# A change to a kernel

A Trainium2 kernel in raw Bass. Each change is traced through the code before it is run; then its result is given, and at the end why.

## The inputs

From the reference program:

~~~python
D_MODEL = 1024
BATCH = 1
SEQ = 256
DEPTH = 2
N_HEADS = 16
HEAD_DIM = D_MODEL // N_HEADS
N_MIXERS = 2
GRID_W = 64
NA_ROWS = 8
NA_COLS = 16
DIL_GROUPS = ((128, 1), (512, 4), (2048, 16))
N_GROUPS = len(DIL_GROUPS)
BAND_BLOCK = 128
D_FF = -(-8 * D_MODEL // (3 * 256)) * 256
RMS_EPS = 1e-6
NEG_INF = -1e30
N_A_LAYERS = (DEPTH + 1) // 2
N_B_LAYERS = DEPTH // 2
DEPTH_2 = 1
CTX_LEN = 256
N_MOD = 6
ADA_SCALE = 0.5
LN_EPS = 1e-5
DN_ALPHA = (2 * DEPTH_2) ** 0.25
DN_BETA = (8 * DEPTH_2) ** -0.25
SSD_HEADS = 8
SSD_HEAD_DIM = 64
SSD_INNER = SSD_HEADS * SSD_HEAD_DIM
SSD_GROUPS = 2
SSD_STATE = 128
SSD_CONV = 3
SSD_CHUNK = 128
SSD_XBC = SSD_INNER + 2 * SSD_GROUPS * SSD_STATE
RWKV_HEADS = 4
RWKV_HEAD_DIM = 64
RWKV_WIDTH = RWKV_HEADS * RWKV_HEAD_DIM
RWKV_DECAY_LORA = 64
RWKV_ICLR_LORA = 64
RWKV_GATE_LORA = 128
RWKV_COLS = 3 * RWKV_WIDTH + 2 * RWKV_DECAY_LORA + 2 * RWKV_ICLR_LORA + RWKV_GATE_LORA
RWKV_LNX_EPS = 64e-5
GLA_HEADS = 4
GLA_KEY_DIM = 32
def setup_inputs(seed=0):
    out = dict(first_inputs(seed))
    for name, value in second_inputs(seed + 1).items():
        if name != "x":
            out[name + "_2"] = value
    return out
def setup_inputs(seed=0):
    import zlib
    import numpy as np
    out = dict(_drawn_inputs(seed))
    spreads = {}
    factors = {'ctx_2': 16.051,
     'c_ctx_2': 5.481,
     'ada_b_2': 2.754,
     'ssd_conv_b_2': 56.67,
     'ssd_dt_bias_2': 37.24,
     'ssd_a_log_2': 30.752,
     'ssd_d_2': 170.854,
     'ssd_norm_w_2': 45.488,
     'rwkv_mu_2': 3.347,
     'rwkv_w0_2': 11.426,
     'rwkv_w2_2': 58.982,
     'rwkv_a0_2': 8.0,
     'rwkv_a2_2': 7.732,
     'rwkv_kk_2': 200.0,
     'rwkv_ka_2': 6.956,
     'rwkv_rk_2': 5.953,
     'rwkv_lnx_w_2': 200.0,
     'rwkv_lnx_b_2': 200.0,
     'gla_gu_2': 17.46,
     'gla_gb_2': 24.003,
     'gla_norm_w_2': 200.0,
     'ln2_b_2': 2.804}
    for name, (base, spread) in spreads.items():
        noise = np.random.default_rng([zlib.crc32(name.encode()), seed]).standard_normal(out[name].shape)
        drawn = base * np.exp(spread * noise) if base else spread * noise
        out[name] = jnp.asarray(drawn.astype(out[name].dtype))
    for name, factor in factors.items():
        out[name] = (out[name] * factor).astype(out[name].dtype)
    return out
~~~

## The kernel

This version passes the check below. Parts that the changes do not touch are left out, as marked.

~~~python
from contextlib import ExitStack
import numpy as np
import concourse.bass as bass
from concourse import mybir
F32 = mybir.dt.float32
F32R = mybir.dt.float32r
I32 = mybir.dt.int32
BF16 = mybir.dt.bfloat16
ALU = mybir.AluOpType
ACT = mybir.ActivationFunctionType
X = mybir.AxisListType.X
P = 128
D = 1024
KC = D // P
SEQ = 256
# ... lines 16 to 19 left out
HEADS = 16
# ... lines 21 to 25 left out
GROUPS = 3
# ... lines 27 to 116 left out
def constants():
# ... lines 118 to 120 left out
    f["ident"] = (p == i)
# ... lines 122 to 193 left out
    return names, {"cst": np.concatenate(parts, 1), "lev_masks": masks, "tri_masks": fm, "rk_masks": blocks,
                   "neg_dist": nd.reshape(P, -1), "na_window": win}
def program(nc, d, out, names):
# ... lines 197 to 208 left out
    psum = ctx.enter_context(nc.psum_tensor("psum", [P, 8, 512], F32))
# ... lines 210 to 229 left out
    def bank(b, n=512, off=0):
        return psum[:, b, off:off + n]
# ... lines 232 to 235 left out
    cst = alloc(sum(n for _, n in names.values()))
    x_tok = alloc(NT, D)
    def C(name):
        o, n = names[name]
        return cst[:, o:o + n]
    ident = C("ident")
# ... lines 242 to 269 left out
    hid_hi_f, hid_hi = both("hid_hi", hid_at, 2, 2 * SEQ)
# ... lines 271 to 427 left out
    def rms_turn_pe(pe, first, between=None):
        k = norm_n["pe"]
        norm_n["pe"] += 1
        if k > RMS_NORMS:
            pe.wait_ge(S("norm_T"), KC * k)
        for t in range(NT):
            if t and between:
                between()
            pe.wait_ge(S("norm_rows"), NT * k + t + 1)
            rows = xn[:, t, :].rearrange("p (i c) -> p c i", c=KC)
            for q in range(4):
                for c in (2 * q, 2 * q + 1):
                    ins = pe.transpose(turned_bank(first, c)[:, t * P:(t + 1) * P], rows[:, c, :], ident)
                if t == NT - 1:
                    ins.then_inc(S("norm_turned"), 1)
    def fill_pe(pe, out, lhs, rhs, n):
        for _ in range(n):
            pe.matmul(out, lhs, rhs, start=True, stop=True, skip_group_check=True)
    def fill_x_pe(pe, b, n):
        fill_pe(pe, bank(b), x_hi[:, 0, 0:P], x_hi[:, 0:2, :].rearrange("p c s -> p (c s)"), n)
    def turn_pe(pe, rows, done):
        for q in range(4):
            for c in (2 * q, 2 * q + 1):
                for t in range(NT):
                    ins = pe.transpose(bank(q, P, (c % 2) * SEQ + t * P),
                                       rows[:, t, :].rearrange("p (i c) -> p c i", c=KC)[:, c, :], ident)
# ... lines 454 to 511 left out
    def experts_pe(pe, tag, n, late=None):
# ... lines 513 to 530 left out
        def down(e, m, i, parity, first, last):
            w = split_item(m, i, 2, D)
            pe.wait_ge(S("ex_hid"), e + (eb + 1))
            for t, f in ([(0, 0), (0, 1), (1, 0), (1, 1)] if last else [(0, 0), (1, 0), (0, 1), (1, 1)]):
                tok = slice(f * SEQ + t * P, f * SEQ + (t + 1) * P)
                for h in range(2):
                    ins = split_product(pe, bank(4 + 2 * t + h), (hid_hi[:, parity, tok], hid_lo[:, parity, tok]),
# ... lines 538 to 579 left out
    def experts_dve(dve, tag, n, base, beside=None, late=None):
# ... lines 581 to 584 left out
        def one(e, used, parity):
# ... lines 586 to 590 left out
            dve.tensor_copy(hid_hi[:, parity, :], gate_act).then_inc(S("ex_chain"), 1)
# ... lines 592 to 626 left out
    dil_qk = [[alloc(GROUPS, 2, SEQ) for _ in range(2)] for _ in range(2)]
    dil_v = [alloc(GROUPS, NT, SEQ) for _ in range(2)]
# ... lines 629 to 644 left out
    DIL_WO = DIL_QKV + 12 * GROUPS
# ... lines 646 to 651 left out
    PAIRS2 = HEADS
# ... lines 653 to 657 left out
    def na_pe(pe):
# ... lines 659 to 681 left out
        def turn(q):
            if q == PAIRS2 - 1:
                fill_pe(pe, bank(6), kT[:, 0, 0:P], kT[:, 0:2, :].rearrange("p c s -> p (c s)"), 3)
# ... lines 685 to 687 left out
            for x in range(2):
                for kc in range(2):
                    ins = pe.transpose(bank(4, P, (2 * x + kc) * P), na_p[:, q % 2, x, kc * P:(kc + 1) * P], ident)
# ... lines 691 to 703 left out
        for s in NA_SLOTS:
# ... lines 705 to 716 left out
            for q in range(PAIRS2):
# ... lines 718 to 728 left out
    def na_act(act):
# ... lines 730 to 743 left out
        for s in NA_SLOTS:
# ... lines 745 to 752 left out
            for q in range(PAIRS2):
# ... lines 754 to 757 left out
            if half == 1 and m < len(NA_ITEMS):
# ... lines 759 to 761 left out
                elif m == 5:
                    act.wait_ge(S("na_bias_in"), 16 * 5)
                    act.dma_start(cst[:, P:], d["cst"][:, P:]).then_inc(S("na_bias_in"), 16)
# ... lines 765 to 768 left out
    def na_dve(dve):
# ... lines 770 to 789 left out
        for s in NA_SLOTS:
# ... lines 791 to 794 left out
            for q in range(PAIRS2):
# ... lines 796 to 812 left out
    DIL_ITEMS = [(hb, g, kind) for hb, kinds in ((0, (0, 1)), (0, (2,)), (1, (0, 1)), (1, (2,)), (2, (0, 1)), (3, (0, 1)),
                                                 (2, (2,)), (3, (2,))) for g in range(GROUPS) for kind in kinds]
    DIL_AT = {item: n for n, item in enumerate(DIL_ITEMS)}
    START = [12, 16, 21, 25, 30, 34, 39, 43, 48, 51, 54, 57, 60, 63, 66, 69]
    VALUES = [max(s + 5, 2 * DIL_AT[q // 4, GROUPS - 1, 2] + 2 + q % 4) for q, s in enumerate(START[:12])] + [72, 72, 73, 74]
    SLOTS2 = range(VALUES[-1] + 1)
    def dil_item(hb, g, kind):
        return DIL_AT[hb, g, kind]
    def dil_pe(pe):
# ... lines 822 to 832 left out
                    for c in range(KC):
                        ins = split_product(pe, o, (xw_hi[:, c, :], xw_lo[:, c, :]), [a[:, c, :] for a in w], c == 0,
                                            c == KC - 1)
                    return ins
            for c in range(KC):
                if n + half == 0:
                    x_part(pe, "dil", c)
                if kind < 2:
                    lhs, rhs = [a[:, c, hs] for a in w], (x_hi[:, c, :], x_lo[:, c, :])
                else:
                    lhs, rhs = (x_hi[:, c, hs], x_lo[:, c, hs]), [a[:, c, :] for a in w]
                ins = split_product(pe, o, lhs, rhs, c == 0, c == KC - 1)
            return ins
        def scores(q):
            hb, hp, t = heads2(q)
            moved(pe, 12 + dil_item(hb, GROUPS - 1, 0))
            moved(pe, 12 + dil_item(hb, GROUPS - 1, 1))
            if q >= 2:
                pe.wait_ge(*at("dil_biased", 2 * q - 2))
            qt, kt = dil_qk[hb % 2]
            for x in range(2):
                r = slice(HD * x, HD * x + HD)
                pe.matmul(bank(2 * (q % 2) + x, SEQ), qt[r, 0, hp, t * P:(t + 1) * P], kt[r, 0, hp, :], start=True, stop=True)
            for k in range(2):
                for y in range(2):
                    for x in range(2):
                        r, o = slice(HD * x, HD * x + HD), (x + y) % 2
                        own = slice(t * P + HD * o, t * P + HD * o + HD)
                        g = 1 + (k + o) % 2
                        ins = pe.matmul(psum[HD * o:HD * o + HD, 2 * (q % 2) + x, SEQ + HD * k:SEQ + HD * k + HD],
                                        qt[r, g, hp, own], kt[r, g, hp, own], start=True, stop=True)
            ins.then_inc(S("dil_scores"), 1)
        def turn(q, x, read):
            u = 2 * q + x
            if u == 0:
                fill_x_pe(pe, 5, 6)
            pe.wait_ge(*at("dil_scaled", u + 1))
            if q:
                pe.wait_ge(*at("dil_pT", u - 1))
            if x and read:
                pe.wait_ge(*at("dil_o", read))
            for j in range(3):
                ins = pe.transpose(bank(4 + x, P, j * P), dil_p[:, x, j * P:(j + 1) * P], ident)
            ins.then_inc(S("dil_turned"), 1)
        def values(q, turns):
            hb, hp, t = heads2(q)
            pe.wait_ge(*at("dil_pT", turns))
            if q:
                pe.wait_ge(*at("dil_o", q))
            moved(pe, 12 + dil_item(hb, GROUPS - 1, 2))
            v = dil_v[hb % 2]
            for j in range(4):
                for x in range(2):
                    e = slice(2 * HD * hp + HD * x, 2 * HD * hp + HD * x + HD)
                    if j < 2:
                        cols_, lhs = slice(0, P), v[:, 0, j, e]
                        rhs = dil_pT[:, q % DIL_RING, x, j * P:(j + 1) * P]
                    else:
                        cols_, lhs = slice(HD * (j - 2), HD * (j - 1)), v[:, j - 1, t, e]
                        rhs = dil_pT[:, q % DIL_RING, x, SEQ + HD * (j - 2):SEQ + HD * (j - 1)]
# ... lines 893 to 898 stand in the diff
                if half == 0:
                    w = take_split(pe, KC, 256)
                    pe.wait_ge(S(f"qkv_moved{n % 2}"), (12 + n) // 2)
                ins = product(n, half, w)
                if half == 1:
                    ins.then_inc(S("item_used"), 1)
            for q in range(PAIRS2):
                if s == VALUES[q]:
                    values(q, sum(s > a + 3 for a in START) + sum(s > a + 4 for a in START))
            for q in range(PAIRS2):
                if s == START[q] + 3:
                    turn(q, 0, 0)
                elif s == START[q] + 4:
                    turn(q, 1, sum(v <= s for v in VALUES))
                elif s == START[q]:
                    scores(q)
    def dil_move(eng, n):
        hb, g, kind = DIL_ITEMS[n]
        m = 12 + n
        eng.wait_ge(S("item_used"), DIL_QKV + n + 1)
        if hb >= 2:
            eng.wait_ge(*at("dil_pv" if kind == 2 else "dil_scores", 4 * (hb - 1)))
        src = bank(6 + m % 2).rearrange("p (a b) -> p a b", a=2)
        if kind < 2:
            yield dil_qk[hb % 2][kind][:, g], src, HD ** -0.5 if kind == 0 else 1.0
        elif g == 0:
            yield dil_v[hb % 2][:, 0], src, 1.0
        elif g == 1:
            for o in range(2):
                rows = slice(HD * o, HD * o + HD)
                yield dil_v[hb % 2][rows, 1 + o], src[rows], 1.0
        else:
            yield dil_v[hb % 2][0:HD, 2], src[0:HD], 1.0
            for t in range(NT):
                yield dil_v[hb % 2][HD:P, 1, t], src[HD:P, 1 - t], 1.0
    def dil_act(act):
        def exp(q, x):
            u = 2 * q + x
            act.wait_ge(*at("dil_max", u + 1))
            if u >= 2:
                act.wait_ge(*at("dil_turned", u - 1))
            act.activation(dil_p[:, x, :], dil_s[:, x, :], ACT.Exp, bias=dil_max[:, u:u + 1],
                           accum_out=dil_sum[:, u:u + 1]).then_inc(S("dil_exp"), 1)
        def turned(q, x):
            act.wait_ge(*at("dil_turned", 2 * q + x + 1))
            if q >= DIL_RING:
                act.wait_ge(*at("dil_pv", q - DIL_RING + 1))
            act.activation(dil_pT[:, q % DIL_RING, x, :], bank(4 + x, DIL_W), ACT.Copy).then_inc(S("dil_pT"), 1)
        for s in SLOTS2:
            n, half = divmod(s, 2)
            if half == 1 and n < len(DIL_ITEMS) and n % 2 == 0:
                for dst, src, f in dil_move(act, n):
                    ins = act.activation(dst, src, ACT.Copy, scale=f)
                ins.then_inc(S("qkv_moved0"), 1)
            for q in range(PAIRS2):
                if s == VALUES[q]:
                    hb, hp, t = heads2(q)
                    act.wait_ge(*at("dil_pv", q + 1))
                    act.activation(by_residue(oT[:, 2 * hb + hp, :])[:, 2 * t:2 * t + 2],
                                   bank(5, P, DIL_W).rearrange("p (r i) -> p r i", r=2), ACT.Copy).then_inc(S("dil_o"), 1)
            for q in range(PAIRS2):
# ... lines 960 to 968 left out
    def dil_dve(dve):
# ... lines 970 to 988 left out
        for s in SLOTS2:
            n, half = divmod(s, 2)
            if half == 1 and n < len(DIL_ITEMS) and n % 2 == 1:
                for dst, src, f in dil_move(dve, n):
                    ins = dve.tensor_scalar(dst, src, f, None, ALU.mult)
                ins.then_inc(S("qkv_moved1"), 1)
            for q in range(PAIRS2):
                if s == START[q] + 2:
                    scaled(q, 0)
                    scaled(q, 1)
                elif s == START[q]:
                    biased(q, 0)
                    biased(q, 1)
            if half == 1 and n < len(DIL_ITEMS):
                lo_dve(dve, DIL_QKV + n + HI)
    def o_split_act(act, done, counts, item):
        for k, cs in enumerate((slice(0, 6), slice(6, 8))):
            act.wait_ge(*at(done, counts[k]))
            act.wait_ge(S("item_used"), item)
            act.activation(x_hi[:, cs, :], oT[:, cs, :], ACT.Copy).then_inc(S("x_hi"), 1)
        for n in range(3, 4 + EARLY):
            hi_act(act, item + n)
    def o_split_dve(dve, key, item):
        for k, cs in enumerate((slice(0, 6), slice(6, 8))):
            dve.wait_ge(S("x_hi"), HI_NO[key] + k + 1)
            dve.tensor_tensor(x_lo[:, cs, :], oT[:, cs, :], x_hi_f[:, cs, :], ALU.subtract).then_inc(S("x_split"), 1)
        for n in range(3, 4 + EARLY):
            lo_dve(dve, item + n)
    def gain_load(act, src, k):
        act.dma_start(gain_b, src.to_broadcast([P, D])).then_inc(S("gain_b"), 16)
    def g_row(name, layer):
        return d[name][layer:layer + 1, :]
    def block1_sp(sp):
        sp.wait_ge(S("x_in"), 16)
        W = d["na_w_qkv"][0]
        for hb, kind in NA_ITEMS:
            load(sp, cols(W, 256 * (4 * kind + hb)), KC, 256)
        for i in range(4):
            load(sp, d["na_w_o"][0].rearrange("(c p) n -> p c n", p=P)[:, :, 256 * i:256 * i + 256], KC, 256)
        ffn_sp(sp, 0)
        W = d["dil_w_qkv"][0]
        for n, (hb, g, kind) in enumerate(DIL_ITEMS):
            load(sp, cols(W, 256 * (12 * g + 4 * kind + hb)), KC, 256)
            if 6 <= n < 6 + FILLS:
                fill_sp(sp, n - 6)
        for i in range(4):
            load(sp, d["dil_w_o"][0].rearrange("(c p) n -> p c n", p=P)[:, :, 256 * i:256 * i + 256], KC, 256)
        ffn_sp(sp, 1)
    def fill_sp(sp, e):
        sp.dma_start(y_rows[256 * e:256 * e + 256, :], d["exp_w1_2"][0, e].rearrange("(r a) n -> r (a n)", a=4)
                     ).then_inc(S("y_filled"), 16)
    def ffn_sp(sp, layer):
        def up(e):
            return [d[n][layer].rearrange("(p c) n -> p c n", p=P)[:, :, bass.ds(e * FF_TILE, FF_TILE)]
                    for n in ("ffn_w_gate", "ffn_w_up")]
        def down(e):
            return d["ffn_w_down"][layer].rearrange("(e p c) n -> e p c n", p=P, c=2)[bass.ds(e, 1)].rearrange(
                "e p c n -> (e p) c n")
        experts_sp(sp, N_FF, up, down)
    def block1_pe(pe):
        pe.wait_ge(S("consts"), 16 * 3)
        rms_turn_pe(pe, 6)
# ... lines 1051 to 1066 stand in the diff
        act.dma_start(x_tok, d["x"][0].rearrange("(t p) c -> p t c", p=P)).then_inc(S("x_in"), 16)
        for k, n in enumerate(("norm_mix_pre", "norm_ffn_pre")):
            act.dma_start(gains[:, 2 * k:2 * k + 2, :], d[n].rearrange("l (p c) -> p l c", p=P)).then_inc(S("consts"), 16)
        act.dma_start(ident, d["cst"][:, 0:P]).then_inc(S("consts"), 16)
        act.wait_ge(S("eps_set"), 3)
        root_table(act)
        rms_root_act(act)
        act.wait_ge(S("consts"), 16 * 3)
        hi_act(act, NA_QKV)
        rms_hi_act(act, gains[:, 0, :], 6)
        hi_act(act, NA_QKV + 1)
        act.dma_start(na_window, d["na_window"]).then_inc(S("na_bias_in"), 16)
        bias_load(act, 0)
        hi_act(act, NA_QKV + EARLY)
        na_act(act)
        o_split_act(act, "na_o", (6, 8), NA_WO)
        residual_act(act, NA_WO + 4)
        rms_root_act(act)
        gain_load(act, g_row("norm_ffn_post", 0), 1)
        rms_hi_act(act, gains[:, 2, :], 0)
        mod1_act(act)
        experts_act(act, "ff0", N_FF, FF0)
        for n in range(EARLY):
            hi_act(act, DIL_QKV + n)
        residual_act(act, DIL_QKV)
        rms_root_act(act)
        for t in range(NT):
            src = d["neg_dist"][:, t * DIL_W:(t + 1) * DIL_W]
            act.dma_start(neg_dist[t], src).then_inc(S("stage_in"), 16)
        gain_load(act, g_row("norm_mix_post", 1), 2)
        rms_hi_act(act, gains[:, 1, :], 6, True)
        hi_act(act, DIL_QKV + EARLY)
        dil_act(act)
        o_split_act(act, "dil_o", (12, 16), DIL_WO)
        residual_act(act, DIL_WO + 4)
        rms_root_act(act)
        gain_load(act, g_row("norm_ffn_post", 1), 3)
        rms_hi_act(act, gains[:, 3, :], 0)
        block2_loads(act)
        experts_act(act, "ff1", N_FF, FF1, ctx_root_act)
        act.wait_ge(S("mod_in"), 16 * 8)
        residual_act(act, MOD)
    def block1_dve(dve):
        dve.memset(rms_eps, RMS_EPS).then_inc(S("eps_set"), 1)
        dve.memset(ln_eps, LN_EPS).then_inc(S("eps_set"), 1)
        dve.memset(lnx_eps, RWKV_LNX_EPS).then_inc(S("eps_set"), 1)
        rms_rows_dve(dve)
        dve.wait_ge(S("consts"), 16 * 3)
        lo_dve(dve, NA_QKV)
        rms_lo_dve(dve, gains[:, 0, :], 6)
        for n in range(1, EARLY + 1):
            lo_dve(dve, NA_QKV + n)
        na_dve(dve)
        o_split_dve(dve, "wo0", NA_WO)
        residual_dve(dve)
        rms_rows_dve(dve)
        rms_lo_dve(dve, gains[:, 2, :], 0)
        experts_dve(dve, "ff0", N_FF, FF0, mod1_take)
        mod_dve(dve)
        for n in range(EARLY):
# ... lines 1127 to 1216 left out
    def mod_pe(pe):
        pe.wait_ge(S("mod_used"), N_ROWS1)
        pe.wait_ge(S("ex_hid"), N_FF)
        for g, (j, v, half) in enumerate(MOD_SUMS):
            if g >= 4:
                pe.wait_ge(*at("mod_done", g - 3))
            for c in range(4):
                ins = pe.transpose(bank(SUM_BANK[g % 4], P, c * P), mod1_acc[:, j, v, 4 * half + c::KC], ident)
# ... lines 1225 to 1260 left out
    def mod2_pe(pe):
# ... lines 1262 to 1266 left out
        for n, (j, half) in enumerate(MOD2_COLS):
            pe.wait_ge(*at("mod2_rows", n + 1))
            for c in range(4):
                ins = pe.transpose(bank(SUM_BANK[n], P, c * P), mod_acc[j][:, 4 * half + c::KC], ident)
# ... lines 1271 to 1464 left out
    def gla_pe(pe):
# ... lines 1466 to 1478 left out
        for dr in range(2):
# ... lines 1480 to 1492 left out
            for t in range(TILES):
                ins = pe.transpose(bank(4, P, t * P), gl_rest[:, t * P:(t + 1) * P], ident)
# ... lines 1495 to 1786 left out
    def ssd_turn_pe(pe, t):
# ... lines 1788 to 1791 left out
        for j in range(4):
            pe.transpose(bank(2 * (t % 2), P, j * P), xbcT[:, j, t * P:(t + 1) * P], ident)
        for j in range(2):
            ins = pe.transpose(bank(2 * (t % 2) + 1, P, j * P), xbcT[:, 4 + j, t * P:(t + 1) * P], ident)
# ... lines 1796 to 1989 left out
        return [alloc(n, 4, HD) for _ in range(2)]
    def flat(a):
        return a.rearrange("p t h i -> p (t h i)")
    top[0] = stage_top
    tt, ab, tf = (blocks_of(TILES) for _ in range(3))
    ab_at, tf_at = stage_top + 2 * TILES * 256, stage_top + 4 * TILES * 256
    w1 = [alloc(TILES, 256) for _ in range(2)]
    v_t = alloc(TILES, 256)
    bonusT = alloc(2, SEQ)
    dec = alloc(2, 2, 8)
    free_slot = [ring_at + SLOT * ((W_OUT + 4 + q) % SLOTS) for q in range(2)]
    top[0] = free_slot[0]
    bT = [alloc(2, ALL) for _ in range(2)]
    top[0] = free_slot[0]
    lmask, xf = blocks_of(2), blocks_of(2)
    top[0] = free_slot[1]
    arb, akm = blocks_of(NT), blocks_of(2)
    spare = aT.rearrange("p a b -> p (a b)")
    rk_mask = spare[:, 0:1152].rearrange("p (d n i) -> p d n i", d=2, n=9)
    ur = [spare[:, 1152 + 256 * q:1408 + 256 * q] for q in range(2)]
    st = [spare[:, 1664 + 128 * q:1792 + 128 * q].rearrange("p (a i) -> p a i", a=2) for q in range(2)]
    faded = [hid.rearrange("p a b -> p (a b)")[:, 128 * q:128 * q + 128].rearrange("p (a i) -> p a i", a=2) for q in range(2)]
    bon = spare[:, 1920:1928].rearrange("p (t h) -> p t h", t=NT)
    uu = [rk[:, 4, 256 * q:256 * q + 256] for q in range(2)]
    sq = mem[:, free_slot[1]:free_slot[1] + 2 * ALL].rearrange("p (a n) -> p a n", a=2)
    head_inv = stat[:, 2, 0:16]
    kd = [flat(a).rearrange("p (a n) -> p a n", a=2) for a in tf]
    lw = [flat(a).rearrange("p (t n) -> p t n", t=TILES) for a in ab]
    aTt = [flat(a).rearrange("p (a n) -> p a n", a=2) for a in tt]
    ex = [a.rearrange("p t n -> p (t n)").rearrange("p (a n) -> p a n", a=2) for a in w1]
    rk_g = gain_b[:, 0:512].rearrange("p (t c) -> p t c", t=NT)
    yk = gate_act.rearrange("p (t c) -> p t c", t=NT)
    yk2 = hid.rearrange("p a b -> p (a b)")[:, 0:512].rearrange("p (t c) -> p t c", t=NT)
    def half(x):
        return slice(HD * x, HD * x + HD)
    def chunk(t, c):
        return slice(t * P + HD * c, t * P + HD * c + HD)
    def steps(dr):
        g = list(range(8)) if dr == 0 else [3, 2, 1, 0, 7, 6, 5, 4]
        return [divmod(c, 2) for c in g]
    RK_UNITS = [(dr, kind, tp) for dr in range(2)
                for kind, tp in (("b", 0), ("k", 0), ("b", 1), ("k", 1), ("rb", 1), ("rk", 1))]
    AV_NO = {m: 3 * u[0] + {0: 0, 1: 1}[u[2]] + (u[1] == "rk") for m, u in enumerate(RK_UNITS) if u[1] in ("k", "rk")}
    LEVELS = 6
    def rwkv_decays_pe(pe):
        pe.wait_ge(S("sd_off"), 6)
        pe.wait_ge(*at("rk_tanh", 1))
        for dr in range(2):
            for t in range(TILES):
                ins = pe.matmul(bank(2 * dr + t // 2, 256, (t % 2) * 256), rk[half(dr), 6, t * P:(t + 1) * P],
                                mats[half(dr), 0, :], start=True, stop=True)
            ins.then_inc(S("rk_z"), 1)
    def rwkv_prep_pe(pe):
        def za(dr):
            for p2 in range(2):
                ins = pe.matmul(bank(6 + p2), mats[half(dr), 1, p2 * P:(p2 + 1) * P], rk[half(dr), 7, :],
                                start=True, stop=True)
            ins.then_inc(S("rk_za"), 1)
        def sums(dr, kind, b):
            for p2 in range(2):
                for t in range(TILES):
# ... lines 2051 to 2056 stand in the diff
        za(0)
        pe.wait_ge(S("rk_sq"), 1)
        for t in range(TILES):
            for p2 in range(2):
                ins = pe.matmul(bank(4, 2, 4 * t + 2 * p2), sq[:, p2, t * P:(t + 1) * P], C("head_cols"), start=True, stop=True)
        ins.then_inc(S("rk_ss"), 1)
        pe.wait_ge(S("rk_a"), 1)
        za(1)
        pe.wait_ge(S("rk_lw"), 2)
        sums(0, "exc", 0)
        sums(0, "inc", 2)
        pe.wait_ge(S("rk_norm"), 1)
        shifted(pe, 5)
        for t in range(TILES):
            for j in range(2):
                ins = pe.transpose(bank(4 + t // 2, P, (t % 2) * 256 + j * P), rk[:, 4 + j, t * P:(t + 1) * P], ident)
        ins.then_inc(S("rk_v"), 1)
        pe.wait_ge(S("rk_a"), 2)
        pe.wait_ge(S("rk_norm"), 2)
        for p2 in range(2):
            for t in range(TILES):
                for x in range(2):
                    j = 4 * t + 2 * p2 + x
                    ins = pe.matmul(bank(6 + p2, P, t * P)[half(x), :], head_inv[:, j:j + 1].to_broadcast([P, HD]), ident, start=True, stop=True)
        ins.then_inc(S("rk_ss"), 1)
        pe.wait_ge(S("rk_vt"), 1)
        sums(1, "exc", 4)
        pe.wait_ge(S("rk_E"), 1)
        for dr in range(2):
            lead = names[f"rk_tail{dr}"][0]
            for p2 in range(2):
                for t in range(TILES):
                    ins = pe.matmul(bank(0, 4, ((dr * 2 + p2) * TILES + t) * 4), lw[dr][:, t, p2 * P:(p2 + 1) * P],
                                    cst[:, lead:lead + 4], start=True, stop=True)
        ins.then_inc(S("rk_c"), 1)
        pe.wait_ge(S("rk_E"), 3)
        sums(1, "inc", 2)
        pe.wait_ge(S("rk_sig"), 1)
        for t in range(NT):
            ins = pe.matmul(bank(1, 256, t * 256), rk[:, 8, CTX + t * P:CTX + (t + 1) * P], mats[:, 2, :], start=True,
                            stop=True)
        ins.then_inc(S("rk_gate"), 1)
        pe.wait_ge(S("rk_E"), 4)
        for dr in range(2):
            pe.wait_ge(S("rk_bk"), dr + 1)
            for n, (rows, b) in enumerate(((bT, 6), (kd, 4))):
                if dr:
                    pe.wait_ge(S("rk_turned"), n + 1)
                for t in range(TILES):
                    for j in range(2):
                        ins = pe.transpose(bank(b + t // 2, P, (t % 2) * 256 + j * P), rows[dr][:, j, t * P:(t + 1) * P],
                                           ident)
                ins.then_inc(S("rk_turn"), 1)
    def rwkv_prep_act(act):
        shift_act(act, 8)
        for dr in range(2):
            act.wait_ge(S("rk_zb"), dr + 1)
            act.activation(lw[dr], lw[dr], ACT.Sigmoid).then_inc(S("rk_lw"), 1)
        for dr in range(2):
            act.wait_ge(*at("rk_za", dr + 1))
            for p2 in range(2):
# ... lines 2118 to 2492 left out
    def out_turn_pe(pe, k, b):
        if k == 2:
            pe.wait_ge(S("o_T"), 2)
        for j, c in enumerate(OUT_PAIRS[k]):
            for t in range(NT):
                ins = pe.transpose(bank(b, P, j * SEQ + t * P), xn[:, t, c * P:(c + 1) * P], ident)
# ... lines 2499 to 2653 left out
    def out_ln_act(act):
# ... lines 2655 to 2662 left out
        for c in range(KC):
            act.wait_ge(S("norm_turned"), 4 * 6 + c // 2 + 1)
            act.activation(aT[:, c, :], turned_bank(ROUTER_BANK, c), ACT.Identity, scale=modT[:, 4, 0, c:c + 1],
                           bias=modT[:, 3, 0, c:c + 1]).then_inc(S("norm_T"), 1)
    ROUTER_BANK = 3
# ... lines 2668 to 2673 left out
                dve.wait_ge(*at("rows_first", 5))
            else:
                dve.wait_ge(S("item_used"), MOE)
            link(dve, "dve", dve.tensor_tensor(xn[:, t, :], banks(4 + 2 * t, 2), g_b, ALU.mult))
            link(dve, "dve", dve.scalar_tensor_tensor(xn[:, t, :], x_tok[:, t, :], DN_ALPHA, xn[:, t, :], ALU.mult, ALU.add))
            row_stats(dve, xn, t)
            dve.bn_aggr(stat[:, 0, 2 * t:2 * t + 2], stat[:, 2, 12 * t:12 * t + 12]).then_inc(S("row_var"), 1)
        def normed(t):
            dve.wait_ge(S("row_root"), 1 + t)
            link(dve, "dve", dve.reciprocal(stat[:, 3, t:t + 1], stat[:, 1, t:t + 1]))
            if t == 0:
                dve.wait_ge(S("ln_rows"), 32)
            x = x_tok[:, t, :]
            link(dve, "dve", dve.tensor_scalar(x, xn[:, t, :], stat[:, 0, 2 * t:2 * t + 1], stat[:, 3, t:t + 1],
                                               ALU.subtract, ALU.mult))
            link(dve, "dve", dve.tensor_tensor(x, x, ln_w[0], ALU.mult))
            link(dve, "dve", dve.tensor_tensor(x, x, ln_b[0], ALU.add))
            row_stats(dve, x_tok, t)
            dve.bn_aggr(stat[:, 0, 8 + 2 * t:10 + 2 * t], stat[:, 2, 12 * t:12 * t + 12]).then_inc(S("norm_var"), 1)
        def rows(t):
            dve.wait_ge(S("norm_root"), LN_ROOTS + 1 + t)
            link(dve, "dve", dve.reciprocal(stat[:, 3, 4 + t:5 + t], stat[:, 1, 4 + t:5 + t]))
            dve.tensor_scalar(xn[:, t, :], x_tok[:, t, :], stat[:, 0, 8 + 2 * t:9 + 2 * t], stat[:, 3, 4 + t:5 + t],
                              ALU.subtract, ALU.mult).then_inc(S("norm_rows"), 1)
        added(0)
        normed(0)
        added(1)
        rows(0)
        normed(1)
        rows(1)
    def last_ln_act(act):
        root_table(act)
        for t in range(NT):
            act.wait_ge(S("row_var"), 3 + t)
            act.activation(stat[:, 1, t:t + 1], stat[:, 0, 2 * t + 1:2 * t + 2], ACT.Sqrt, bias=ln_eps
                           ).then_inc(S("row_root"), 1)
    def last_ln_dve(dve):
        dve.wait_ge(S("ln_rows"), 64)
        for t in range(NT):
            x = x_tok[:, t, :]
            dve.wait_ge(S("row_root"), 3 + t)
            link(dve, "dve", dve.reciprocal(stat[:, 3, t:t + 1], stat[:, 1, t:t + 1]))
            link(dve, "dve", dve.tensor_scalar(x, x, stat[:, 0, 2 * t:2 * t + 1], stat[:, 3, t:t + 1], ALU.subtract,
                                               ALU.mult))
            link(dve, "dve", dve.tensor_tensor(x, x, ln_w[1], ALU.mult))
            dve.tensor_tensor(x, x, ln_b[1], ALU.add).then_inc(S("x_final"), 1)
    def rows_hi_act(act):
        for t in range(NT):
            ins = act.activation(xr_hi[:, t * KC:(t + 1) * KC, :], xn[:, t, :].rearrange("p (i c) -> p c i", c=KC), ACT.Copy)
        ins.then_inc(S("xr_hi"), 1)
        act.dma_start(x_rows.rearrange("(t p) c -> p t c", p=P), xn).then_inc(S("x_saved"), 16)
    def rows_lo_dve(dve):
        dve.wait_ge(*at("xr_hi", 1))
        for t in range(NT):
            ins = dve.tensor_tensor(xr_lo[:, t * KC:(t + 1) * KC, :], xn[:, t, :].rearrange("p (i c) -> p c i", c=KC),
                                    xr_hi_f[:, t * KC:(t + 1) * KC, :], ALU.subtract)
        ins.then_inc(S("xr_lo"), 1)
    def router_pe(pe):
        pe.wait_ge(*at("router_in", 16))
        for t in range(NT):
# ... lines 2734 to 2739 stand in the diff
    def router_act(act):
        act.wait_ge(*at("routed", 1))
        act.activation(scores, bank(3, NT * EXPERTS).rearrange("p (t e) -> p t e", t=NT), ACT.Sigmoid
                       ).then_inc(S("router_scores"), 1)
    def router_dve(dve):
        dve.wait_ge(*at("router_scores", 1))
        link(dve, "dve", dve.tensor_tensor(sel, scores, bc(vr("router_b"), 1, NT), ALU.add))
        for t in range(NT):
            for g in range(EGROUPS):
                ins = dve.max(g8[:, t, g, :], sel[:, t, 8 * g:8 * g + 8])
        link(dve, "dve", ins)
        link(dve, "dve", dve.tensor_tensor(gs, g8[:, :, :, 0], g8[:, :, :, 1], ALU.add))
        for t in range(NT):
            other, own = bc(gs[:, t, :], 1, 8), bc(gs[:, t, :], 2, 8)
            r3, e3 = (a[:, t, :].rearrange("p (g o) -> p g o", g=8) for a in (gr, g_eq))
            link(dve, "dve", dve.tensor_tensor(r3, other, own, ALU.is_gt))
            link(dve, "dve", dve.tensor_tensor(e3, other, own, ALU.is_equal))
            link(dve, "dve", dve.tensor_tensor(g_eq[:, t, :], g_eq[:, t, :], C("below8"), ALU.mult))
            link(dve, "dve", dve.tensor_tensor(gr[:, t, :], gr[:, t, :], g_eq[:, t, :], ALU.add))
            link(dve, "dve", dve.tensor_reduce(g_in[:, t, :], r3, X, ALU.add))
            link(dve, "dve", dve.tensor_scalar(g_in[:, t, :], g_in[:, t, :], TOP_GROUPS - 0.5, None, ALU.is_lt))
            link(dve, "dve", dve.tensor_scalar(g_out[:, t, :], g_in[:, t, :], -1.0, 1e30, ALU.add, ALU.mult))
            s3 = sel[:, t, :].rearrange("p (g o) -> p g o", g=8)
            link(dve, "dve", dve.tensor_tensor(s3, s3, bc(g_in[:, t, :], 2, 8), ALU.mult))
            link(dve, "dve", dve.tensor_tensor(s3, s3, bc(g_out[:, t, :], 2, 8), ALU.add))
            link(dve, "dve", dve.max(t8[:, t, :], sel[:, t, :]))
            link(dve, "dve", dve.match_replace(picked[:, t, :], t8[:, t, :], sel[:, t, :], -3e38))
            ins = dve.tensor_tensor(picked[:, t, :], picked[:, t, :], sel[:, t, :], ALU.not_equal)
            ins.then_inc(S("picked"), 1)
        dve.wait_ge(*at("picked", NT))
        for t in range(NT):
            link(dve, "dve", dve.tensor_tensor(gate[:, t, :], picked[:, t, :], scores[:, t, :], ALU.mult))
            link(dve, "dve", dve.tensor_reduce(w_sum[:, t:t + 1], gate[:, t, :], X, ALU.add))
            link(dve, "dve", dve.reciprocal(w_sum[:, t:t + 1], w_sum[:, t:t + 1]))
            ins = dve.tensor_scalar(gate[:, t, :], gate[:, t, :], w_sum[:, t:t + 1], ROUTED_SCALE, ALU.mult, ALU.mult)
            ins.then_inc(S("gates"), 1)
    sh_hid = hid.rearrange("p a b -> p (a b)")[:, 0:2 * SEQ]
    def shared_pe(pe):
        pe.wait_ge(*at("sh_up_in", 32))
        for k in range(2):
            for f in range(2):
                for c in range(KC):
                    w = w_rows[1][k].rearrange("p (c n) -> p c n", c=KC)
                    ins = pe.matmul(bank(2 * k, SEQ, f * SEQ), w[:, c, f::2], aT[:, c, :], start=c == 0, stop=c == KC - 1)
            ins.then_inc(S("sh_up"), 1)
    def shared_down_pe(pe):
        pe.wait_ge(*at("sh_down_in", 16))
        pe.wait_ge(*at("sh_hid", 1))
        for f in range(2):
            for t in range(NT):
                for h in range(2):
                    ins = pe.matmul(bank(4 + 2 * t + h), sh_hid[:, f * SEQ + t * P:f * SEQ + (t + 1) * P],
                                    w_down[1][0][:, f, 512 * h:512 * h + 512], start=f == 0, stop=f == 1,
                                    skip_group_check=True)
        ins.then_inc(S("sh_down"), 1)
    def shared_act(act):
        act.wait_ge(*at("sh_up", 1))
        act.activation(gate_act, bank(0), ACT.Silu).then_inc(S("sh_silu"), 1)
    def shared_dve(dve):
        dve.wait_ge(*at("sh_silu", 1))
# ... lines 2800 to 2816 left out
    def turn_places_pe(pe):
# ... lines 2818 to 2820 left out
        for t in range(NT):
            pe.transpose(psum[0:EXPERTS, 7, t * P:(t + 1) * P], gate[:, t, :], ident)
            ins = pe.transpose(psum[0:EXPERTS, 7, SEQ + t * P:SEQ + (t + 1) * P], place[:, t, :], ident)
        ins.then_inc(S("places_turned"), 1)
    def spare_end_pe(pe):
# ... lines 2826 to 2828 left out
        for n, rhs in enumerate((C("cum0"), ident)):
# ... lines 2830 to 2978 left out
    def gather_pe(pe, b, u):
# ... lines 2980 to 2987 left out
        if b >= 2:
            for i in range(2):
                for x in range(2):
                    ins = pe.transpose(bank((3, 2)[u % 2], P, 256 * i + P * x),
                                       x_in_rows[q][x].rearrange("p (i c) -> p c i", c=KC)[:, 2 * u + i, :], ident)
# ... lines 2993 to 3022 left out
    def moe_pe(pe):
# ... lines 3024 to 3043 left out
        for k in range(len(PAIRS)):
# ... lines 3045 to 3067 left out
            for f in range(2):
                ins = pe.transpose(bank(1, P, f * P), hid_tok[:, f::2], ident)
# ... lines 3070 to 3132 left out
            if k == 0:
                slot_at_dve(dve, 2)
            elif x and b + 3 < BATCHES:
                slot_at_dve(dve, b + 3)
            if x == 0 and b + 3 < BATCHES:
                for n in range(2):
                    one_hot_dve(dve, 2 * b + 6 + n)
            if k == 1:
                picks_dve(dve)
            elif 2 <= k < 2 + TOP_K:
                gate_dve(dve, k - 2)
        y_dve(dve, len(PAIRS) - 1)
        for r in range(3):
            for t in range(NT):
                add_taken(dve, r, t)
        for t in range(NT):
            add_taken(dve, 3, t)
            for h in range(2):
                link(dve, "dve", dve.bn_stats(stat[:, 2, 12 * t + 6 * h:12 * t + 6 * h + 6],
                                              x_tok[:, t, 512 * h:512 * h + 512]))
            dve.bn_aggr(stat[:, 0, 2 * t:2 * t + 2], stat[:, 2, 12 * t:12 * t + 12]).then_inc(S("row_var"), 1)
    def take_pool(pool):
        pool.wait_ge(*at("row8_at", 1))
        pool.wait_ge(*at("x_gathered", 4 * BATCHES))
        pool.wait_ge(*at("mx_up", 46))
        for r in range(4):
            if r == 0:
                for q in range(2):
                    pool.wait_ge(*at(f"y_out{q}", 16 * 2))
                    pool.wait_ge(S(f"y_put{q}"), 16 * 21)
            elif r == 1:
                y_put(pool, len(PAIRS) - 2)
            elif r == 2:
                y_put(pool, len(PAIRS) - 1)
                pool.wait_ge(S("y_put0"), 16 * 22)
                pool.wait_ge(*at("mx_y", 47))
            elif r == 3:
                pool.wait_ge(S("y_put1"), 16 * 22)
            rows = (SPARES + EXPERTS - (4, 4, 2, 0)[r]) * OWN
            for t in range(NT):
                for n, dst in round_of(r, t):
                    pool.indirect_dma_start(dst, None, y_rows[0:rows, :],
                                            bass.IndirectOffsetOnAxis(ap=row8_at[:, t, n:n + 1], axis=0),
                                            bounds_check=rows - 1, oob_is_err=False
                                            ).then_inc(S(taken_done(r, t)), 16)
    def add_taken(dve, r, t):
        if t == 0 or r in (0, 3):
            dve.wait_ge(*at(taken_done(r, t), 16 * (2 if r in (0, 3) else 4)))
        for n, y_t in round_of(r, t):
            link(dve, "dve", dve.scalar_tensor_tensor(x_tok[:, t, :], y_t, gate8[:, t, n:n + 1], x_tok[:, t, :], ALU.mult,
                                                      ALU.add))
    def block2_sp(sp):
        mix_in_sp(sp)
        sp.wait_ge(S("sd_diag"), 4)
        for i in range(4):
            q = ITEM_SLOT[W_OUT + i]
            sp.dma_start(ring[:, q, :].rearrange("p (c w) -> p c w", c=KC),
                         d["w_out_2"][0].rearrange("(c p) n -> p c n", p=P)[:, :, 256 * i:256 * i + 256]
                         ).then_inc(S(f"slot_loaded{q}"), 16)
        moe_sp(sp)
# ... lines 3193 to 3199 stand in the diff
        rwkv_prep_pe(pe)
        rwkv_a_pe(pe)
        rwkv_levels_pe(pe)
# ... lines 3203 to 3210 stand in the diff
        shared_down_pe(pe)
        moe_pe(pe)
    def block2_act(act):
        ctx_out_act(act)
        x_root_act(act)
        norm_n["act"] += 1
        for c in range(0, KC, 2):
            x_out(act, c)
        mixed_act(act)
        rwkv_prep_act(act)
        rwkv_a_act(act)
        rwkv_levels_act(act)
        out_early_act(act)
        rwkv_end_act(act)
        wo_act(act)
        out_ln_act(act)
        rows_hi_act(act)
        router_act(act)
        shared_act(act)
        act.wait_ge(*at("sh_hid", 1))
        ln_load(act, 1)
        moe_act(act)
        last_ln_act(act)
    def block2_dve(dve):
        x_rows_dve(dve)
        for c in range(1, KC, 2):
            x_out(dve, c)
        mixed_dve(dve)
        rwkv_prep_dve(dve)
        rwkv_a_dve(dve)
        rwkv_levels_dve(dve)
        rwkv_scan_dve(dve)
        rwkv_end_dve(dve)
        wo_dve(dve)
        out_ln_dve(dve, g1_b)
        rows_lo_dve(dve)
        router_dve(dve)
        shared_dve(dve)
        rank_dve(dve)
        moe_dve(dve)
        last_ln_dve(dve)
    def block2_pool(pool):
        mixed_pool(pool)
        rwkv_prep_pool(pool)
        ssd_norm_pool(pool)
        rwkv_levels_pool(pool)
        out_early_pool(pool)
        moe_pool(pool)
        take_pool(pool)
    with ctx:
        block = ctx.enter_context(nc.Block())
        @block.sync
        def _(sp):
            block1_sp(sp)
            block2_sp(sp)
            for t in range(NT):
                sp.wait_ge(*at("x_final", t + 1))
                sp.dma_start(out.rearrange("a (t p) c -> p (a t) c", p=P)[:, t, :], x_tok[:, t, :]
                             ).then_inc(S("stored"), 16)
            sp.wait_ge(*at("stored", 32))
# ... lines 3271 to 3333 left out
~~~

## The check

Each version is built for the chip and then run in the instruction-level simulator with its race detector on. The run must end, and the outputs must be finite and agree with the reference within bounds. A version can fail by a data race, a semaphore race, a deadlock, NaN or inf, wrong values, a read of memory that it has not written, or a refusal by the build. The simulator fills memory that was never written with NaN and refuses most reads of bytes that still belong to an earlier tile.

## Change 1, to the kernel above

~~~diff
--- before.py
+++ after.py
@@ -893,6 +893,9 @@
                     ins = pe.matmul(psum[HD * x:HD * x + HD, 5, DIL_W + cols_.start:DIL_W + cols_.stop], lhs, rhs,
                                     start=j == 0, stop=j >= 2, skip_group_check=True)
             ins.then_inc(S("dil_pv"), 1)
+            if q >= PAIRS2 - 4:
+                fill_pe(pe, bank(6 + (12 + dil_item(3, GROUPS - 1, 2)) % 2, SEQ), dil_qk[0][0][:, 0, 0, 0:P],
+                        dil_qk[0][0][:, 0, 0, :], 1)
         for s in SLOTS2:
             n, half = divmod(s, 2)
             if n < len(DIL_ITEMS):
@@ -1051,16 +1054,16 @@
         na_pe(pe)
         fill_pe(pe, bank(6), kT[:, 0, 0:P], kT[:, 0:2, :].rearrange("p c s -> p (c s)"), 3)
         rows_product(pe, "wo0", (0, 6))
-        fill_x_pe(pe, 0, 12)
+        fill_x_pe(pe, 0, 20)
         rms_turn_pe(pe, 0)
         experts_pe(pe, "ff0", N_FF, mod_pe)
         pe.wait_ge(*at("mod_done", MOD_DONE))
-        fill_x_pe(pe, 0, 12)
+        fill_x_pe(pe, 0, 25)
         rms_turn_pe(pe, 6)
         dil_pe(pe)
         fill_pe(pe, bank(0), dil_qk[0][0][:, 0, 0, 0:P], dil_qk[0][0][:, 0, :, :].rearrange("p c s -> p (c s)"), 3)
         rows_product(pe, "wo1", (0, 6))
-        fill_x_pe(pe, 0, 12)
+        fill_x_pe(pe, 0, 20)
         rms_turn_pe(pe, 0)
         experts_pe(pe, "ff1", N_FF, mod2_pe)
     def block1_act(act):
@@ -2051,6 +2054,7 @@
                     ins = pe.matmul(bank(b + p2, P, t * P), lw[dr][:, t, p2 * P:(p2 + 1) * P], C(f"rk_{kind}{dr}"),
                                     start=True, stop=True)
             ins.then_inc(S("rk_c"), 1)
+        fill_pe(pe, bank(4, SEQ), ident, cst[:, 0:SEQ], 3)
         shifted(pe, 7)
         for n in (len(MIX_JOBS) - 2, len(MIX_JOBS) - 1):
             mix_moved(pe, n)
@@ -2734,6 +2738,8 @@
             for c in range(KC):
                 if t == 0:
                     pe.wait_ge(S("norm_T"), KC * 6 + c + 1)
+                if c == KC // 2:
+                    fill_pe(pe, bank(0, SEQ), ident, cst[:, 0:SEQ], 1)
                 ins = pe.matmul(bank(3, EXPERTS, t * EXPERTS), aT[:, c, t * P:(t + 1) * P], router_w[:, c, :],
                                 start=c == 0, stop=c == KC - 1)
         ins.then_inc(S("routed"), 1)
@@ -3193,7 +3199,7 @@
     def block2_pe(pe):
         ctx_turn_pe(pe)
         pe.wait_ge(S("x_added"), NT * 3 + 1)
-        fill_pe(pe, bank(4), hid_hi[:, 0, 0:P], hid_hi[:, 0, :], 12)
+        fill_pe(pe, bank(4), hid_hi[:, 0, 0:P], hid_hi[:, 0, :], 23)
         rms_turn_pe(pe, 0)
         pe.wait_ge(S("norm_T"), KC * 6)
         mixed_pe(pe)
@@ -3203,8 +3209,8 @@
         rwkv_scan_pe(pe)
         wo_pe(pe)
         fill_y = bank(0, SEQ, SEQ), ident, cst[:, 0:SEQ]
-        fill_pe(pe, *fill_y, 7)
-        rms_turn_pe(pe, ROUTER_BANK, lambda: fill_pe(pe, *fill_y, 5))
+        fill_pe(pe, *fill_y, 12)
+        rms_turn_pe(pe, ROUTER_BANK, lambda: fill_pe(pe, *fill_y, 8))
         router_pe(pe)
         shared_pe(pe)
         rank_pe(pe)
~~~

### Trace

1. The diff, hunk by hunk.
 - (a) `values(q)`: for q of 12 to 15, one fill matmul into 256 columns of a bank computed from `dil_item(3, GROUPS - 1, 2)`. It reads `dil_qk[0][0]`.
 - (b) `block1_pe`: three `fill_x_pe(pe, 0, n)` counts go 12 to 20, 12 to 25 and 12 to 20. They use bank 0 and read `x_hi`.
 - (c) `rwkv_prep_pe`: three fills into bank 4, columns 0 to 255, before `shifted(pe, 7)`. They read `ident` and `cst[:, 0:256]`.
 - (d) `router_pe`: one fill into bank 0, columns 0 to 255, at c == 4 of each t, inside the bank 3 group.
 - (e) `block2_pe`: the bank 4 fill count goes 12 to 23.
 - (f) `fill_y` counts go 7 to 12 and 5 to 8, in bank 0, columns 256 to 511.
 No semaphore increment or wait changes.

2. Hunk (a), which bank? DIL_ITEMS gives hb 0 kinds 0,1 as items 0-5, its kind 2 as 6-8, hb 1 as 9-14 and 15-17, hb 2 kinds 0,1 as 18-23, hb 3 kinds 0,1 as 24-29, hb 2 kind 2 as 30-32, and hb 3 kind 2 as 33-35. So `dil_item(3, 2, 2)` is 35, 12 + 35 = 47 is odd, and the bank is 7, columns 0 to 255.

3. Is bank 7 still being read when the fill starts? Product 35 runs in slots 70 and 71 into bank 7. `dil_move(dve, 35)` reads it in slot 71: n is odd, so DVE takes it, and g == 2 yields three copies with the increment of `qkv_moved1` on the last. VALUES for q = 12 to 15 is 72, 72, 73, 74, all after product 35 in PE order. Inside `values(12)`, with hb = q // 4 = 3, `moved(pe, 12 + dil_item(hb, GROUPS - 1, 2))` is `moved(pe, 47)`. Its body is left out. Its sibling wait, `pe.wait_ge(S(f"qkv_moved{n % 2}"), (12 + n) // 2)`, shows the counting by parity, so item 47 would need its own move counted, which is the last DVE read of bank 7. The wait stands before the matmuls of `values`, hence before the fill.

4. Does the fill disturb another bank's work? In slots 72 to 74 the live banks are 5 (outputs), and 4 and 5 (turns through `bank(4 + x, ...)`). A `start=True` clears bits only in its own 2 KiB bank, as the Trainium skill's PSUM page states, so bank 5 is not touched. The `dil_pv` increment sits on the last real matmul before the fill, and ACT then reads bank 5 while PE writes bank 7: different banks, no collision.

5. Operands of (a): `dil_qk[0][0]` is [P, 3, 2, 256], so `[:, 0, 0, 0:P]` is [128, 128] and `[:, 0, 0, :]` is [128, 256], matching the 256-column output. Who wrote it last? Item 18 (hb 2, g 0, kind 0), even, by ACT. `scores(8)` waits `moved` for items 22 and 23. Item 22 is on ACT too, and the skill calls ACT a strict FIFO. hb 3 uses `dil_qk[1]`, so no later writer falls inside slots 72 to 74. The unchanged fill after `dil_pe` reads the same tensor later still, and any writer that is ordered behind that one is ordered behind these.

6. After the fill, who touches bank 7? PE goes on to the bank 0 fill and `rows_product(pe, "wo1", (0, 6))`. Any reader of products there waits on a later PE increment, and matmuls complete in program order, so the garbage in bank 7 is overwritten or unread.

7. Hunk (b): could more fills outlast a guard on `x_hi` or bank 0? The next writer of `x_hi` is the normalised-row path on ACT, gated by `norm_turned`. The transposes carrying that increment follow the fills in the same PE stream. The same dependency holds for 12, 20 or 25 repetitions. The first fill of each set meets the same waits as before, and the last is covered by a later completion. Only time is added.

8. Hunk (c): operands. `cst[:, 0:SEQ]` spans `ident` and 128 further constant columns, loaded by `act.dma_start(cst[:, P:], ...)` in the first attention part. Does PE know that load is done here? `sums` and `head_cols` read the same region in this function, and SSD and GLA work lies in between; the precise wait is in left-out lines. Shapes are [128,128] and [128,256], F32, legal. No printed line writes `cst` again.

9. Is bank 4 free at (c)? The fills come ahead of `shifted(pe, 7)`, the two `mix_moved` waits and `rk_sq`. The original first write of bank 4 comes only after `pe.wait_ge(S("rk_sq"), 1)`. So a reader of bank 4 ordered only by those waits would now race. Which readers are there? `rwkv_decays_pe` writes banks 0 to 3. `za(0)`, directly after the two `mix_moved` waits, writes banks 6 and 7, and two waits fit two alternating product banks there. `ssd_turn_pe` uses banks 0 to 3. `gla_pe` transposes into bank 4; its consumers and its place relative to this function are left out. The printed lines therefore show no unfinished reader of bank 4, and do not fully close the question either. This is the weakest place.

10. Does the fill in (c) destroy bank 4 data needed later? The next PE writes there are the `head_cols` matmuls with `start=True`, each group one matmul, so stale contents are replaced.

11. Hunk (d): at t = 0, c = 4, PE has waited `norm_T` at 48 + 5 = 53; at t = 1, nothing new. Bank 0, columns 0 to 255: is anything live? `fill_y` already writes the other half of that bank, without waiting, before the transposes. A bank-level reader would already meet it. For the lower half, the next use is `bank(2 * k, SEQ, f * SEQ)` with k = 0 in `shared_pe`, which starts with c == 0 and overwrites it. Its only printed wait is `sh_up_in`, a load. `router_act` reads bank 3, and `shared_act` reads bank 0 only after `sh_up`. So nothing reads the lower half in between.

12. Does (d) break the router's accumulation? The group is in bank 3; `start` in bank 0 clears bits of bank 0 only. c = 4 is neither first nor last, and `routed` stays on the last real matmul, since `ins` is not rebound by the fill.

13. Hunk (e): the writer of `hid_hi` and the bank 4 predecessor are guarded as before by the `x_added` wait, and only the repetition count grows. Hunk (f): the lambda runs once, for t == 1, after the t = 0 transposes. The turned banks cannot include bank 0's upper half, since five fills already landed there between the two t passes; eight land in the same bytes.

14. Deadlock: no new wait is added, and the fills wait for nothing. Space: nothing is allocated. Finite values: fills feed no output, and their operands are data that the kernel's own matmuls and transposes have already read.

15. Weighing: (a), (b), (d), (e) and (f) close on printed lines or on PE order. The riskiest new access is the bank 4 write in (c), moved ahead of the prep waits; the `za(0)` bank choice and the banks 0 to 3 of the decays suggest that no neighbour uses bank 4, but left-out lines decide. For the fill in bank 7 the closing line is `moved(pe, 12 + dil_item(hb, GROUPS - 1, 2))`. The forecast is a pass, with a PSUM race on bank 4 as the alternative.

Verdict before the run: it passes the check (chance of passing: 76 in 100).

### Result

The version failed with a data race.

~~~text
PsumBankConflict: PSUM bank conflict (core 0): PE WRITE(psum) and the earlier Activation READ(psum) both use PSUM bank 0, partitions 0-31, and nothing orders them: the earlier instruction is Activation instruction #674 and engine PE is only synchronized with Activation instructions through #673.
Prior Instruction I-12550 : ACT Activation wait:S[norm_turned]>=27 out=[dt.float32@mem_49_set+19376:[[53200, 128], [1, 256]]] in=[dt.float32@psum_set:[[4096, 128], [1, 256]], dt.float32@mem_49_set+25229:[[53200, 128], [1, 1]], dt.float32@mem_49_set+25245:[[53200, 128], [1, 1]], 0] func=ActivationFunctionType.Identity  update:S[norm_T]++1
Current Instruction I-8818 :  PE Matmult wait:S[norm_T]>=53 out=[dt.float32@psum_set:[[4096, 128], [1, 256]]] in=[dt.float32@mem_49_set+12288:[[53200, 128], [1, 256]], dt.float32@mem_49_set+12288:[[53200, 128], [1, 128]]] start_tensor_calc=True stop_tensor_calc=True tile_size=(128, 128) tile_position=(0, 0) 
~~~

## Trying a fix

The PE write is the `router_pe` fill: its wait, `norm_T` >= 53, is `KC * 6 + c + 1` at c = 4, t = 0. `out_ln_act` increments `norm_T` after each chunk, so 53 covers chunks 0 to 4, through Activation #673. Activation #674 is chunk 5: its `norm_turned` wait is 24 + 5 // 2 + 1 = 27, and it reads bank 0, columns 0 to 255. The line `if c == KC // 2:` set the fault off; step 11 overlooked this reader of `turned_bank(ROUTER_BANK, c)`. The fill must follow count 54, which PE already awaits at c = 5. Placing it there keeps the fill inside the group with no added wait, and needs no guess about another free bank.

~~~diff
--- before.py
+++ after.py
@@ -2739,5 +2739,5 @@
                 if t == 0:
                     pe.wait_ge(S("norm_T"), KC * 6 + c + 1)
-                if c == KC // 2:
+                if c == KC // 2 + 1:
                     fill_pe(pe, bank(0, SEQ), ident, cst[:, 0:SEQ], 1)
                 ins = pe.matmul(bank(3, EXPERTS, t * EXPERTS), aT[:, c, t * P:(t + 1) * P], router_w[:, c, :],
~~~

At c = 5 the wait for 54 covers #674. Chunks 6 and 7 are unlikely to read bank 0: its lower half holds chunk 5, and `fill_y` overwrites its upper half between the two row passes. At t = 1 the reads are already covered, and `shared_pe` later starts bank 0 afresh. No semaphore count or space total changes. The remaining risk is a second fault behind this one, but the other fills stand earlier in PE order, so a pass is likely. Chance of passing: 92 in 100.

The patched version passed the check.

The run confirms that the conflict is gone and that the check meets no second fault; the patched version was not run on a chip. The patch cures the fault by placing the fill behind a wait that `router_pe` already had: the fill is now ordered after the copy of chunk 5, and no wait is added. It gives up one chunk of lead: the fill follows the wait for chunk 5 instead of chunk 4. The other hunks passed together with it, and none was tested alone.

## Why change 1 failed

The rule is on the Trainium skill's PSUM page: a TensorE write and a ScalarE read of one bank and quadrant must be ordered. A chip is exposed too: the accesses can collide, or the fill can replace chunk 5 before ACT copies it to `aT`.

Before the change, the next write to the lower half of bank 0 was in `shared_pe`, after the router's last wait, 56.

The trace in hindsight. Step 11 went wrong: "So nothing reads the lower half in between." It considered `router_act` and `shared_act` but not `out_ln_act`, and never asked which chunks were still unread at its own count. Its remark that a bank-level reader would already meet `fill_y` also fails: both sets of `fill_y` fills precede the t = 1 transposes that raise `norm_turned`, so they come before ACT's copies, while the new fill at t = 0 can run in the middle of them. Step 15 repeats the error when it counts (d) among the hunks that close on printed lines or on PE order.

The body of `turned_bank` is left out, but the printed code points to the layout. The router writes bank 3 after waiting only 49, one chunk copied, so a second chunk in bank 3 would be written beside its own reader. One chunk per bank from 3 likely puts chunk 5 at 3 + 5 = 8, wrapping to bank 0. `fill_y` using only the upper half, `bank(0, SEQ, SEQ)`, fits that. Step 13 excluded the upper half from the turned data and left the lower half unexamined.

The alternative named in steps 9 and 15, a race on bank 4 in `rwkv_prep_pe`, is not what failed. The patched version keeps that fill and passes in the simulator.

To carry over. When a matmul, a filler included, is placed inside a loop that waits for another engine chunk by chunk, list the chunks not yet awaited at that trip and the PSUM bank and quadrants of each. The matmul must write none of them unless something else orders it after their reads.
